# A change to a kernel

A Trainium2 kernel in raw Bass. Each change is traced through the code before it is run; then its result is given, and at the end why.

## The inputs

From the reference program:

~~~python
D_MODEL = 1024
BATCH = 1
SEQ = 512
DEPTH = 2
N_MIXERS = 2
N_RET_LAYERS = (DEPTH + 1) // 2
N_DSA_LAYERS = DEPTH // 2
D_FF = 2816
RMS_EPS = 1e-6
RET_HEADS = 4
RET_DK = D_MODEL // RET_HEADS
RET_DV = 2 * RET_DK
RET_CHUNK = 128
ROT_BASE = 10000.0
RET_IN = 2 * RET_HEADS * RET_DK + 2 * RET_HEADS * RET_DV
DSA_HEADS = 8
DSA_HEAD_DIM = D_MODEL // DSA_HEADS
DSA_Q_RANK = 256
DSA_KV_RANK = 256
IDX_HEADS = 8
IDX_DIM = 64
TOPK_MAX = 256
Q_BLOCK = 128
DSA_IN = DSA_Q_RANK + DSA_KV_RANK + IDX_DIM + IDX_HEADS
kernel_name = 'hybrid_retention_dsa_macaron'
_drawn_inputs = setup_inputs
def setup_inputs(seed: int = 0) -> dict:
    key = jax.random.key(seed)
    ks = iter(jax.random.split(key, 32))
    def w(shape, fan_in):
        return jax.random.normal(next(ks), shape, jnp.float32) * (fan_in ** -0.5)
    def gain(shape):
        return 1.0 + 0.02 * jax.random.normal(next(ks), shape, jnp.float32)
    NR, ND = N_RET_LAYERS, N_DSA_LAYERS
    return {
        'x': jax.random.normal(next(ks), (BATCH, SEQ, D_MODEL), jnp.float32),
        'norm_ffn1': gain((DEPTH, D_MODEL)),
        'w_ffn1_in': w((DEPTH, D_MODEL, 2 * D_FF), D_MODEL),
        'w_ffn1_out': w((DEPTH, D_FF, D_MODEL), D_FF),
        'norm_mix': gain((DEPTH, D_MODEL)),
        'norm_ffn2': gain((DEPTH, D_MODEL)),
        'w_ffn2_in': w((DEPTH, D_MODEL, 2 * D_FF), D_MODEL),
        'w_ffn2_out': w((DEPTH, D_FF, D_MODEL), D_FF),
        'ret_w_in': w((NR, D_MODEL, RET_IN), D_MODEL),
        'ret_w_out': w((NR, RET_HEADS * RET_DV, D_MODEL), RET_HEADS * RET_DV),
        'dsa_w_in': w((ND, D_MODEL, DSA_IN), D_MODEL),
        'dsa_q_norm': gain((ND, DSA_Q_RANK)),
        'dsa_kv_norm': gain((ND, DSA_KV_RANK)),
        'dsa_w_uq': w((ND, DSA_Q_RANK, DSA_HEADS * DSA_HEAD_DIM), DSA_Q_RANK),
        'dsa_w_qidx': w((ND, DSA_Q_RANK, IDX_HEADS * IDX_DIM), DSA_Q_RANK),
        'dsa_kidx_g': gain((ND, IDX_DIM)),
        'dsa_kidx_b': 0.02 * jax.random.normal(next(ks), (ND, IDX_DIM), jnp.float32),
        'dsa_w_uk': w((ND, DSA_KV_RANK, DSA_HEADS, DSA_HEAD_DIM), DSA_KV_RANK),
        'dsa_w_uv': w((ND, DSA_KV_RANK, DSA_HEADS, DSA_HEAD_DIM), DSA_KV_RANK),
        'dsa_w_out': w((ND, DSA_HEADS * DSA_HEAD_DIM, D_MODEL), DSA_HEADS * DSA_HEAD_DIM),
        'final_norm': gain((D_MODEL,)),
    }
def setup_inputs(seed=0):
    import zlib
    import numpy as np
    out = dict(_drawn_inputs(seed))
    spreads = {}
    factors = {'norm_ffn1': 3.043,
     'norm_ffn2': 4.071,
     'dsa_q_norm': 5.059,
     'dsa_kv_norm': 8.0,
     'dsa_kidx_g': 5.427,
     'dsa_kidx_b': 5.04,
     'final_norm': 2.95}
    for name, (base, spread) in spreads.items():
        noise = np.random.default_rng([zlib.crc32(name.encode()), seed]).standard_normal(out[name].shape)
        drawn = base * np.exp(spread * noise) if base else spread * noise
        out[name] = __import__('jax').numpy.asarray(drawn.astype(out[name].dtype))
    for name, factor in factors.items():
        out[name] = (out[name] * factor).astype(out[name].dtype)
    return out
~~~

## The kernel

This version passes the check below. Parts that the changes do not touch are left out, as marked.

~~~python
from contextlib import ExitStack
import numpy as np
import concourse.bass as bass
from concourse import mybir
P = 128
D_MODEL, SEQ, D_FF = 1024, 512, 2816
EPS = 1e-6
CHUNKS = D_MODEL // P
BLOCKS = SEQ // P
FF_TILES = D_FF // P
RET_HEADS, RET_DK, RET_DV = 4, 256, 512
ROT_BASE = 10000.0
RET_TILES = RET_HEADS * RET_DV // P
V_TILES = RET_DV // P
HEADS, HEAD_DIM = 8, 128
RANK = 256
IDX_HEADS, IDX_DIM = 8, 64
IDX_COLS = IDX_DIM + IDX_HEADS
TOP_K = min(256, SEQ // 4)
MASKED, TAKEN = -3.0e38, -3.4e38
UNSELECTED = -1.0e37
UNIT = 2048
HALF_TILES = FF_TILES // 2
OUT_UNIT = HALF_TILES * P
FFN_IN_UNITS, FFN_OUT_UNITS = FF_TILES, 2 * CHUNKS
FFN_UNITS = FFN_IN_UNITS + FFN_OUT_UNITS
RET_HEAD_UNITS = 6
RET_IN_UNITS, RET_OUT_UNITS = RET_HEADS * RET_HEAD_UNITS, CHUNKS
DSA_OUT_UNITS = 4
DSA_SIZES = [UNIT, CHUNKS * IDX_COLS, UNIT // 2, UNIT // 2, RANK // P * IDX_HEADS * IDX_DIM] \
    + [UNIT] * (3 + DSA_OUT_UNITS)
DSA_UNITS = len(DSA_SIZES)
assert DSA_UNITS % 2 == 0
SUBLAYERS = ("ffn", "ret", "ffn", "ffn", "dsa", "ffn")
UNITS_OF = {"ffn": FFN_UNITS, "ret": RET_IN_UNITS + RET_OUT_UNITS, "dsa": DSA_UNITS}
FIRST_UNIT = [sum(UNITS_OF[k] for k in SUBLAYERS[:s]) for s in range(len(SUBLAYERS) + 1)]
TILES_OF = {"ffn": FF_TILES, "ret": RET_TILES, "dsa": 0}
FIRST_TILE = [sum(TILES_OF[k] for k in SUBLAYERS[:s]) for s in range(len(SUBLAYERS) + 1)]
STATS = []
for _s, _kind in enumerate(SUBLAYERS):
    STATS.append(("norm", _s))
    if _kind == "ret":
        STATS += [("head", h) for h in range(RET_HEADS)]
STATS.append(("norm", len(SUBLAYERS)))
POOL_CHUNKS = CHUNKS // 2
FP32, FP32R = mybir.dt.float32, mybir.dt.float32r
ALU = mybir.AluOpType
ACT = mybir.ActivationFunctionType
def stat_count(which):
    return STATS.index(which) + 1
def broadcast_count(which):
    dsa = ("norm", SUBLAYERS.index("dsa"))
    return len([w for w in STATS[:stat_count(which)] if w != dsa])
def square_ops(which):
    if which == ("norm", 0):
        return 2 + 2 * POOL_CHUNKS
    return {"norm": 1 + 2 * CHUNKS, "head": V_TILES - 1}[which[0]]
def squares_before(which):
    return sum(square_ops(w) for w in STATS[:STATS.index(which)])
def hybrid_trunk_kernel(nc, x_in, w_ffn_in, w_ffn_out, w_ret_in, w_ret_out, w_dsa, w_dsa_idx,
                        gains_in, rotary_in, decay_in, out):
    with ExitStack() as ctx:
        build(nc, ctx, x_in, w_ffn_in, w_ffn_out, w_ret_in, w_ret_out, w_dsa, w_dsa_idx,
              gains_in, rotary_in, decay_in, out)
def build(nc, ctx, x_in, w_ffn_in, w_ffn_out, w_ret_in, w_ret_out, w_dsa, w_dsa_idx,
          gains_in, rotary_in, decay_in, out):
    top = (nc.sbuf_base + 63) // 64 * 64
    def place(name, width, dtype=FP32):
        nonlocal top
        t = nc.alloc_sbuf_tensor_at(name, [P, width], dtype, offset=top)
        top += (4 * width + 31) // 32 * 32
        return t
    x_res = place("x_res", CHUNKS * SEQ)
    xn_hi = place("xn_hi", CHUNKS * SEQ, FP32R)
    xn_lo = place("xn_lo", CHUNKS * SEQ, FP32R)
    w_raw = [place(f"w_raw{n}", UNIT) for n in range(2)]
    w_hi = [place(f"w_hi{n}", UNIT, FP32R) for n in range(2)]
    w_lo = [place(f"w_lo{n}", UNIT, FP32R) for n in range(2)]
    temp_at = top
    temp = place("temp", 4 * SEQ)
    r_norm = place("r_norm", SEQ)
    square = place("square", SEQ)
    square_sum = place("square_sum", SEQ)
    identity = place("identity", P)
    ones = place("ones", P)
    diagonal = place("diagonal", SEQ)
    GAINS = 7 * CHUNKS + 6
    gains = place("gains", GAINS)
    minus_half = place("minus_half", 16)
    mean_sq = place("mean_sq", BLOCKS)
    r_col = place("r_col", BLOCKS)
    head_r_col = place("head_r_col", BLOCKS)
    arena = top
    gated_hi = place("gated_hi", FF_TILES * SEQ, FP32R)
    gated_lo = place("gated_lo", FF_TILES * SEQ, FP32R)
    rot_cos = place("rot_cos", SEQ)
    rot_sin = place("rot_sin", SEQ)
    decay = place("decay", SEQ)
    after_tables = top
    top = arena
    ret_hi = place("ret_hi", RET_TILES * SEQ, FP32R)
    ret_lo = place("ret_lo", RET_TILES * SEQ, FP32R)
    q_rot = place("q_rot", 2 * SEQ)
    k_rot = place("k_rot", 2 * SEQ)
    v_tok = place("v_tok", BLOCKS * RET_DV)
    from_key = [sum(SEQ - P * i for i in range(j)) for j in range(BLOCKS + 1)]
    to_query = [sum(P * (i + 1) for i in range(b)) for b in range(BLOCKS + 1)]
    scores = place("scores", from_key[BLOCKS])
    r_head = place("r_head", SEQ)
    assert top <= arena + 8 * FF_TILES * SEQ
    top = arena
    q_heads = place("q_heads", HEADS * SEQ)
    o_hi = nc.alloc_sbuf_tensor_at("o_hi", [P, HEADS * SEQ], FP32R, offset=arena)
    k_heads = place("k_heads", HEADS * SEQ)
    v_at = top
    v_heads = place("v_heads", BLOCKS * D_MODEL)
    latents = nc.alloc_sbuf_tensor_at("latents", [P, 2 * BLOCKS * RANK], FP32, offset=v_at)
    o_lo = nc.alloc_sbuf_tensor_at("o_lo", [P, HEADS * SEQ], FP32R, offset=top)
    latent_hi = [place(f"latent_hi{n}", SEQ, FP32R) for n in range(4)]
    latent_lo = [place(f"latent_lo{n}", SEQ, FP32R) for n in range(4)]
    k_idx = place("k_idx", SEQ)
    q_idx = place("q_idx", IDX_HEADS * IDX_DIM // P * SEQ)
    idx_scores = place("idx_scores", to_query[BLOCKS])
    select_bias = place("select_bias", to_query[BLOCKS])
    probs_t = [place(f"probs_t{n}", SEQ) for n in range(3)]
    k_tok = place("k_tok", BLOCKS * IDX_DIM)
    k_twice = place("k_twice", BLOCKS * P)
    idx_w = place("idx_w", BLOCKS * IDX_HEADS)
    k_mean = place("k_mean", BLOCKS)
    sum_sq = place("sum_sq", 3 * BLOCKS)
    mean_sq3 = place("mean_sq3", 3 * BLOCKS)
    r_col3 = place("r_col3", 3 * BLOCKS)
    best8 = place("best8", 8)
    minus_max = place("minus_max", 4)
    row_sum = place("row_sum", 4)
    row_inv = place("row_inv", 4)
    bank = [ctx.enter_context(nc.psum_tensor(f"bank{n}", [P, SEQ], FP32)) for n in range(8)]
    def sem(name):
        return ctx.enter_context(nc.semaphore(name))
    x_loaded = [sem(f"x_loaded{n}") for n in range(CHUNKS // 2)]
    gains_loaded, rotary_loaded = sem("gains_loaded"), sem("rotary_loaded")
    gate0_loaded = sem("gate0_loaded")
    gate0_hi_made, gate0_lo_made = sem("gate0_hi_made"), sem("gate0_lo_made")
    x_squared, x_squares_added = sem("x_squared"), sem("x_squares_added")
    decay_loaded, decay_reloaded = sem("decay_loaded"), sem("decay_reloaded")
    raw_loaded = [sem(f"raw_loaded{n}") for n in range(2)]
    w_hi_made, w_lo_made = sem("w_hi_made"), sem("w_lo_made")
    unit_done = sem("unit_done")
    half_done = sem("half_done")
    x_updated = sem("x_updated")
    xn_hi_made, xn_lo_made = sem("xn_hi_made"), sem("xn_lo_made")
    squares_done = sem("squares_done")
    stat_done = sem("stat_done")
    mean_done = sem("mean_done")
    r_col_done = sem("r_col_done")
    diagonal_done = sem("diagonal_done")
    broadcast_done = sem("broadcast_done")
    r_ready = sem("r_ready")
    temp_filled = sem("temp_filled")
    silu_done = sem("silu_done")
    gated_done = sem("gated_done")
    gated_hi_made, gated_lo_made = sem("gated_hi_made"), sem("gated_lo_made")
    vector_step = sem("vector_step")
    rotary_scaled = sem("rotary_scaled")
    qk_done, qk_rotated = sem("qk_done"), sem("qk_rotated")
    v_scaled = sem("v_scaled")
    scores_done, scores_decayed = sem("scores_done"), sem("scores_decayed")
    ret_out_done = sem("ret_out_done")
    ret_squared = sem("ret_squared")
    consts_made = sem("consts_made")
    latents_copied, latents_squared, latents_scaled = (
        sem("latents_copied"), sem("latents_squared"), sem("latents_scaled"))
    idx_done = sem("idx_done")
    k_copied, k_centred, k_squared, k_scaled = (
        sem("k_copied"), sem("k_centred"), sem("k_squared"), sem("k_scaled"))
    mean3_done, r_col3_done = sem("mean3_done"), sem("r_col3_done")
    latents_turned, k_turned = sem("latents_turned"), sem("k_turned")
    latent_hi_made, latent_lo_made, k_idx_made = (
        sem("latent_hi_made"), sem("latent_lo_made"), sem("k_idx_made"))
    q_idx_done, q_idx_copied = sem("q_idx_done"), sem("q_idx_copied")
    dots_done, relu_done, weighted = sem("dots_done"), sem("relu_done"), sem("weighted")
    causal_done, bias_made = sem("causal_done"), sem("bias_made")
    proj_done, proj_copied = sem("proj_done"), sem("proj_copied")
    logits_done, max_done, exp_done, probs_done = (
        sem("logits_done"), sem("max_done"), sem("exp_done"), sem("probs_done"))
    probs_turned, probs_t_copied = sem("probs_turned"), sem("probs_t_copied")
    o_done, o_hi_made, o_lo_made = sem("o_done"), sem("o_hi_made"), sem("o_lo_made")
    y_done = sem("y_done")
    stored = sem("stored")
    block = ctx.enter_context(nc.Block())
    STAT_BANK = 7
    DSA_BLOCKS = range(TOP_K // P, BLOCKS)
    DOTS = [(b, hh) for b in DSA_BLOCKS for hh in range(IDX_HEADS)]
    DOT_BANKS = (4, 5, 6, 7)
    PROJ_BANKS = (0, 1, 4, 5)
    STEPS = [(b, h) for b in range(BLOCKS) for h in range(HEADS)]
    EARLY_ROUNDS, FIRST_ROUND_STEP = 2, 6
    Q_IDX_TILES = IDX_HEADS * IDX_DIM // P
    def cols(t, i, width=SEQ):
        return t[:, bass.ts(i, width)]
    def tile(t, i):
        return t[:, i * P:(i + 1) * P]
    def unit_size(u):
        for s, kind in enumerate(SUBLAYERS):
            n = u - FIRST_UNIT[s]
            if n < UNITS_OF[kind]:
                if kind == "ffn" and n >= FFN_IN_UNITS:
                    return OUT_UNIT
                return DSA_SIZES[n] if kind == "dsa" else UNIT
    def gain(norm, k):
        return gains[:, bass.ds(norm * CHUNKS + k, 1)]
    def squares_of(e):
        return cols((q_rot, k_rot)[e // 2], e % 2)
    def latent_bank(n):
        return bank[(5, 6, 2, 3)[n]]
    def scores_of(b):
        return idx_scores[:, to_query[b]:to_query[b + 1]]
    def step_bufs(i):
        keys = P * (STEPS[i][0] + 1)
        return (keys, bank[i % 3][:, :keys], cols(temp, i % 4)[:, :keys], bank[3 + i % 2][:, :keys],
                probs_t[i % 3][:, :keys], slice(i % 4, i % 4 + 1))
    def four_heads(t, q):
        part = t[:, :].rearrange("p (h t) -> p h t", h=HEADS)
        return part[:, 4 * (q % 2):4 * (q % 2) + 4, P * (q // 2):P * (q // 2 + 1)]
    def results_bank(q):
        return bank[5 + q % 3]
    @block.sync
    def _(sp):
        def load(u, source, pair=0):
            if u >= 2:
                sp.wait_ge(w_lo_made, u - 1 + 2 * pair)
            sp.dma_start(w_raw[u % 2][:, :source.shape[-1]], source).then_inc(raw_loaded[u % 2], 16)
        for s, kind in enumerate(SUBLAYERS):
            u0 = FIRST_UNIT[s]
            if kind == "ffn":
                f = SUBLAYERS[:s].count("ffn")
                first = 0
                if s == 0:
                    half = UNIT // 2
                    sp.dma_start(gains[:, :], gains_in).then_inc(gains_loaded, 16)
                    for k in range(0, CHUNKS, 2):
                        sp.dma_start(x_res[:, k * SEQ:(k + 2) * SEQ], x_in[:, k * SEQ:(k + 2) * SEQ])\
                            .then_inc(x_loaded[k // 2], 16)
                        if k == 0:
                            sp.dma_start(w_raw[0][:, :half], w_ffn_in[0][:, :half])\
                                .then_inc(gate0_loaded, 16)
                    sp.dma_start(w_raw[0][:, half:], w_ffn_in[0][:, half:]).then_inc(raw_loaded[0], 16)
                    load(1, w_ffn_in[1])
                    sp.dma_start(rot_cos[:, :], rotary_in[0]).then_inc(rotary_loaded, 16)
                    sp.dma_start(rot_sin[:, :], rotary_in[1]).then_inc(rotary_loaded, 16)
                    sp.dma_start(decay[:, :], decay_in[0]).then_inc(decay_loaded, 16)
                    first = 1
                with sp.Fori(0, FFN_IN_UNITS // 2 - first) as i:
                    for n in range(2):
                        load(u0 + 2 * first + n, w_ffn_in[2 * i + (f * FFN_IN_UNITS + 2 * first + n)], i)
                with sp.Fori(0, FFN_OUT_UNITS // 2) as i:
                    for n in range(2):
                        load(u0 + FFN_IN_UNITS + n, w_ffn_out[2 * i + (f * FFN_OUT_UNITS + n)], i)
            elif kind == "ret":
                with sp.Fori(0, RET_IN_UNITS // 2) as i:
                    for n in range(2):
                        load(u0 + n, w_ret_in[2 * i + n], i)
                with sp.Fori(0, RET_OUT_UNITS // 2) as i:
                    for n in range(2):
                        load(u0 + RET_IN_UNITS + n, w_ret_out[2 * i + n], i)
            else:
                half, idx = UNIT // 2, DSA_SIZES[1]
                sources = [w_dsa[0], w_dsa_idx[:, :idx], w_dsa[1][:, :half], w_dsa[1][:, half:],
                           w_dsa_idx[:, idx:]] + [w_dsa[n] for n in range(2, 5 + DSA_OUT_UNITS)]
                for n, source in enumerate(sources):
                    load(u0 + n, source)
        for k in range(CHUNKS):
            sp.wait_ge(y_done, k + 1)
            sp.dma_start(out[:, k, :], cols(x_res, k)).then_inc(stored, 16)
        sp.wait_ge(stored, 16 * CHUNKS)
    @block.gpsimd
    def _(pool):
        nc.gpsimd.memset(minus_half[:, :], -0.5).then_inc(consts_made, 1)
        nc.gpsimd.memset(ones[:, :], 1.0).then_inc(consts_made, 1)
        nc.gpsimd.memset(identity[:, :], 0.0).then_inc(consts_made, 1)
        pool.wait_ge(consts_made, 3)
        nc.gpsimd.affine_select(out=identity[:, :], in_=identity[:, :], compare_op=ALU.not_equal,
                                fill=1.0, base=0, pattern=[[-1, P]],
                                channel_multiplier=1).then_inc(consts_made, 1)
        def sum_norm_squares(s, chunk_ready):
            before = squares_before(("norm", s))
            nc.gpsimd.memset(square_sum[:, :], 0.0).then_inc(squares_done, 1)
            def chunk(k):
                chunk_ready(k)
                pool.wait_ge(squares_done, 2 * k + (before + 1))
                nc.gpsimd.tensor_tensor(square[:, :], cols(x_res, k), cols(x_res, k), ALU.mult)\
                    .then_inc(squares_done, 1)
                pool.wait_ge(squares_done, 2 * k + (before + 2))
                nc.gpsimd.tensor_tensor(square_sum[:, :], square_sum[:, :], square[:, :], ALU.add)\
                    .then_inc(squares_done, 1)
            if s == 0:
                for k in range(POOL_CHUNKS):
                    chunk(k)
                pool.wait_ge(x_squares_added, 2)
                pool.wait_ge(squares_done, before + 1 + 2 * POOL_CHUNKS)
                nc.gpsimd.tensor_tensor(square_sum[:, :], square_sum[:, :], cols(temp, 0), ALU.add)\
                    .then_inc(squares_done, 1)
            else:
                with pool.Fori(0, CHUNKS) as k:
                    chunk(k)
        def inverse_rms(which, to):
            pool.wait_ge(mean_done, stat_count(which))
            nc.gpsimd.tensor_tensor(to[:, :], mean_sq[:, :], minus_half[:, :BLOCKS], ALU.pow)\
                .then_inc(r_col_done, 1)
        sum_norm_squares(0, lambda k: pool.wait_ge(x_loaded[k // 2], 16))
        for s, kind in enumerate(SUBLAYERS):
            inverse_rms(("norm", s), r_col)
            if kind == "ret":
                for h in range(RET_HEADS):
                    before = squares_before(("head", h))
                    pool.wait_ge(ret_squared, V_TILES * h + 2)
                    nc.gpsimd.tensor_tensor(square_sum[:, :], squares_of(0), squares_of(1), ALU.add)\
                        .then_inc(squares_done, 1)
                    for e in range(2, V_TILES):
                        pool.wait_ge(ret_squared, V_TILES * h + e + 1)
                        pool.wait_ge(squares_done, before + e - 1)
                        nc.gpsimd.tensor_tensor(square_sum[:, :], square_sum[:, :], squares_of(e),
                                                ALU.add).then_inc(squares_done, 1)
                    if h + 1 < RET_HEADS:
                        pool.wait_ge(scores_decayed, BLOCKS * (h + 1))
                        pool.dma_start(decay[:, :], decay_in[h + 1]).then_inc(decay_reloaded, 16)
                    inverse_rms(("head", h), head_r_col)
            if kind == "dsa":
                for n, part in enumerate((slice(0, 2 * BLOCKS), slice(2 * BLOCKS, 3 * BLOCKS))):
                    pool.wait_ge(mean3_done, n + 2)
                    nc.gpsimd.tensor_tensor(r_col3[:, part], mean_sq3[:, part], minus_half[:, part],
                                            ALU.pow).then_inc(r_col3_done, 1)
                nc.gpsimd.memset(select_bias[:, :P], 0.0).then_inc(causal_done, 1)
                pool.wait_ge(causal_done, 1)
                nc.gpsimd.affine_select(out=select_bias[:, :P], in_=select_bias[:, :P],
                                        compare_op=ALU.is_ge, fill=UNSELECTED, base=0,
                                        pattern=[[-1, P]], channel_multiplier=1)\
                    .then_inc(causal_done, 1)
                for n, b in enumerate(DSA_BLOCKS):
                    pool.wait_ge(weighted, IDX_HEADS * (n + 1))
                    own = idx_scores[:, to_query[b + 1] - P:to_query[b + 1]]
                    nc.gpsimd.affine_select(out=own, in_=own, compare_op=ALU.is_ge, fill=MASKED,
                                            base=0, pattern=[[-1, P]], channel_multiplier=1)\
                        .then_inc(causal_done, 1)
            sum_norm_squares(s + 1, lambda k: pool.wait_ge(x_updated, k + (CHUNKS * s + 1)))
        inverse_rms(("norm", len(SUBLAYERS)), r_col)
    @block.scalar
    def _(act):
        copy = ACT.Copy
        def split_unit(u, pair=0):
            size = unit_size(u)
            act.wait_ge(raw_loaded[u % 2], 16 * (u // 2 + 1) + 16 * pair)
            if u >= 2:
                act.wait_ge(unit_done, u - 1 + 2 * pair)
            nc.scalar.activation(w_hi[u % 2][:, :size], w_raw[u % 2][:, :size], copy)\
                .then_inc(w_hi_made, 1)
        def stream_hi(norm, k):
            nc.scalar.activation(cols(xn_hi, k), cols(x_res, k), copy, scale=gain(norm, k))\
                .then_inc(xn_hi_made, 1)
        def copy_broadcast(which, to):
            act.wait_ge(broadcast_done, broadcast_count(which))
            nc.scalar.activation(to[:, :], bank[STAT_BANK][:, :], copy).then_inc(r_ready, 1)
        def gated_tile(count, slot, hi, index):
            gate = cols(temp, 2 * slot)
            act.wait_ge(temp_filled, count)
            nc.scalar.activation(gate, gate, ACT.Silu).then_inc(silu_done, 1)
            act.wait_ge(gated_done, count)
            nc.scalar.activation(cols(hi, index), gate, copy).then_inc(gated_hi_made, 1)
        def residual(s, d):
            act.wait_ge(x_updated, CHUNKS * s + 1 + d)
            stream_hi(s + 1, d)
        half = UNIT // 2
        act.wait_ge(gains_loaded, 16)
        for k in range(CHUNKS):
            if k % 2 == 0:
                act.wait_ge(x_loaded[k // 2], 16)
            stream_hi(0, k)
            if k == 0:
                act.wait_ge(gate0_loaded, 16)
                nc.scalar.activation(w_hi[0][:, :half], w_raw[0][:, :half], copy)\
                    .then_inc(gate0_hi_made, 1)
        act.wait_ge(raw_loaded[0], 16)
        nc.scalar.activation(w_hi[0][:, half:], w_raw[0][:, half:], copy).then_inc(w_hi_made, 1)
        for k in range(POOL_CHUNKS, CHUNKS):
            nc.scalar.activation(cols(temp, k - POOL_CHUNKS), cols(x_res, k), ACT.Square)\
                .then_inc(x_squared, 1)
        split_unit(1)
        for s, kind in enumerate(SUBLAYERS):
            u0, tile0 = FIRST_UNIT[s], FIRST_TILE[s]
            last = s == len(SUBLAYERS) - 1
            if kind == "ffn":
                def in_pair(first, pair):
                    for n in range(2):
                        step = 2 * first + n
                        split_unit(u0 + step + 2, pair)
                        if step == 0:
                            copy_broadcast(("norm", s), r_norm)
                        gated_tile(tile0 + step + 1 + 2 * pair, n, gated_hi, step + 2 * pair)
# ... lines 399 to 402 left out
                def out_tile(first, i):
                    for n in range(2):
                        if last and first == CHUNKS - 1:
                            continue
                        split_unit(u0 + FFN_IN_UNITS + 2 * first + n + 2, i)
                    if not last:
                        residual(s, first + i)
# ... lines 410 to 431 left out
                    def silu(e):
                        act.wait_ge(temp_filled, tile0 + V_TILES * h + e + 1)
                        nc.scalar.activation(cols(temp, e), cols(temp, e), ACT.Silu)\
                            .then_inc(silu_done, 1)
                    def result_hi(e):
                        n = V_TILES * h + e
                        act.wait_ge(gated_done, tile0 + n + 1)
                        nc.scalar.activation(cols(ret_hi, n), cols(temp, e), copy)\
                            .then_inc(gated_hi_made, 1)
# ... lines 441 to 459 left out
                def copy_latents(part):
                    for b in range(BLOCKS):
                        nc.scalar.activation(cols(latents, part * BLOCKS + b, RANK),
                                             bank[b][:, part * RANK:(part + 1) * RANK], copy,
                                             scale=r_col[:, b:b + 1]).then_inc(latents_copied, 1)
                def square_latents(part):
                    act.wait_ge(latents_copied, (part + 1) * BLOCKS)
                    for b in range(BLOCKS):
                        n, at = part * BLOCKS + b, 2 * part * BLOCKS + b
                        nc.scalar.activation(cols(temp, n, RANK), cols(latents, n, RANK), ACT.Square,
                                             accum_out=sum_sq[:, at:at + 1]).then_inc(latents_squared, 1)
                def latent_parts(part):
                    for n in (2 * part, 2 * part + 1):
                        act.wait_ge(latents_turned, n + 1)
                        nc.scalar.activation(latent_hi[n][:, :], latent_bank(n)[:, :], copy,
                                             scale=gains[:, 7 * CHUNKS + n:7 * CHUNKS + n + 1])\
                            .then_inc(latent_hi_made, 1)
# ... lines 477 to 526 left out
                def exps(i):
                    _, _, probs, _, _, at = step_bufs(i)
                    act.wait_ge(max_done, i + 1)
                    nc.scalar.activation(probs, probs, ACT.Exp, bias=minus_max[:, at], scale=-1.0,
                                         accum_out=row_sum[:, at]).then_inc(exp_done, 1)
                def copy_probs_t(i):
                    _, _, _, turned, to, _ = step_bufs(i)
                    act.wait_ge(probs_turned, i + 1)
                    if i >= 3:
                        act.wait_ge(o_done, i - 2)
                    nc.scalar.activation(to, turned, copy).then_inc(probs_t_copied, 1)
                def result_hi(q):
                    act.wait_ge(o_done, 4 * (q + 1))
                    nc.scalar.activation(four_heads(o_hi, q),
                                         results_bank(q)[:, :].rearrange("p (h t) -> p h t", h=4), copy)\
                        .then_inc(o_hi_made, 1)
# ... lines 543 to 557 left out
    def _(dve):
        steps = [0]
        def link(instruction):
            steps[0] += 1
            instruction.then_inc(vector_step, 1)
            dve.wait_ge(vector_step, steps[0])
        def split_unit(u, pair=0):
            size = unit_size(u)
            dve.wait_ge(w_hi_made, u + 1 + 2 * pair)
            nc.vector.tensor_tensor(w_lo[u % 2][:, :size], w_raw[u % 2][:, :size],
                                    w_hi[u % 2][:, :size].bitcast(FP32), ALU.subtract)\
                .then_inc(w_lo_made, 1)
        def stream_lo(norm, k):
            dve.wait_ge(xn_hi_made, CHUNKS * norm + 1 + k)
            nc.vector.scalar_tensor_tensor(cols(xn_lo, k), cols(x_res, k), gain(norm, k),
                                           cols(xn_hi, k).bitcast(FP32), ALU.mult, ALU.subtract)\
                .then_inc(xn_lo_made, 1)
        def mean_square(which, width):
            dve.wait_ge(stat_done, stat_count(which))
            nc.vector.tensor_scalar(mean_sq[:, :], bank[STAT_BANK][:, :BLOCKS], 1.0 / width, EPS,
                                    ALU.mult, ALU.add).then_inc(mean_done, 1)
        def spread(which, r):
            dve.wait_ge(r_col_done, stat_count(which))
            for b in range(BLOCKS):
                last = nc.vector.tensor_scalar(tile(diagonal, b), identity[:, :], r[:, b:b + 1], None,
                                               ALU.mult)
            last.then_inc(diagonal_done, 1)
        def fill_temp(slot, gate, value, factor):
            nc.vector.tensor_tensor(cols(temp, 2 * slot), gate[:, :], r_norm[:, :], ALU.mult)
            nc.vector.tensor_tensor(cols(temp, 2 * slot + 1), value[:, :], factor[:, :], ALU.mult)\
                .then_inc(temp_filled, 1)
        def gated_tile(count, slot, hi, lo, index):
            gate = cols(temp, 2 * slot)
            dve.wait_ge(silu_done, count)
            nc.vector.tensor_tensor(gate, gate, cols(temp, 2 * slot + 1), ALU.mult)\
                .then_inc(gated_done, 1)
            dve.wait_ge(gated_hi_made, count)
            nc.vector.tensor_tensor(cols(lo, index), gate, cols(hi, index).bitcast(FP32),
                                    ALU.subtract).then_inc(gated_lo_made, 1)
        def update(s, d, n, factor):
            nc.vector.scalar_tensor_tensor(cols(x_res, d), bank[4 + n][:, :], factor, cols(x_res, d),
                                           ALU.mult, ALU.add).then_inc(x_updated, 1)
# ... lines 600 to 619 left out
        for s, kind in enumerate(SUBLAYERS):
# ... lines 621 to 626 left out
                def in_pair(first, pair):
                    for n in range(2):
                        step = 2 * first + n
                        if step == 0:
                            dve.wait_ge(r_ready, broadcast_count(("norm", s)))
                        dve.wait_ge(unit_done, u0 + step + 1 + 2 * pair)
                        fill_temp(n, bank[2 * n], bank[2 * n + 1], r_norm)
                        split_unit(u0 + step + 2, pair)
                        gated_tile(tile0 + step + 1 + 2 * pair, n, gated_hi, gated_lo, step + 2 * pair)
# ... lines 636 to 639 left out
                def out_tile(d, n, pair):
                    u = u0 + FFN_IN_UNITS + 2 * d
                    at_end = last and d == CHUNKS - 1
                    if not at_end:
                        split_unit(u + 2, pair)
                    dve.wait_ge(unit_done, u + 2 + 2 * pair)
                    update(s, d + pair, n, 0.5)
                    if not at_end:
                        split_unit(u + 3, pair)
                    if not last:
                        stream_lo(s + 1, d + pair)
# ... lines 651 to 660 left out
                def rotate(to, even, odd):
                    for n, (a, b, op) in enumerate(((even, odd, ALU.subtract), (odd, even, ALU.add))):
                        nc.vector.tensor_tensor(cols(temp, 2 * n), a[:, :], rot_cos[:, :], ALU.mult)
                        link(nc.vector.tensor_tensor(cols(temp, 2 * n + 1), b[:, :], rot_sin[:, :],
                                                     ALU.mult))
                        done = nc.vector.tensor_tensor(cols(to, n), cols(temp, 2 * n),
                                                       cols(temp, 2 * n + 1), op)
                    done.then_inc(qk_rotated, 1)
# ... lines 669 to 686 left out
                    def scale_gate(e):
                        if e % 2 == 0:
                            dve.wait_ge(half_done, 2 * h + e // 2 + 1)
                        else:
                            dve.wait_ge(unit_done, u + 5 + e // 2)
                        nc.vector.tensor_tensor(cols(temp, e), bank[4 + e][:, :], r_norm[:, :], ALU.mult)\
                            .then_inc(temp_filled, 1)
                    def gate_result(e):
                        dve.wait_ge(silu_done, tile0 + V_TILES * h + e + 1)
                        steps[0] += 1
                        nc.vector.tensor_tensor(cols(temp, e), cols(temp, e), bank[e][:, :], ALU.mult)\
                            .then_inc(vector_step, 1)
                        return steps[0]
                    def norm_result(e, gated):
                        n = V_TILES * h + e
                        dve.wait_ge(vector_step, gated)
                        nc.vector.tensor_tensor(cols(temp, e), cols(temp, e), r_head[:, :], ALU.mult)\
                            .then_inc(gated_done, 1)
                        dve.wait_ge(gated_hi_made, tile0 + n + 1)
                        nc.vector.tensor_tensor(cols(ret_lo, n), cols(temp, e),
                                                cols(ret_hi, n).bitcast(FP32), ALU.subtract)\
                            .then_inc(gated_lo_made, 1)
# ... lines 709 to 724 left out
                def out_tile(d, n, pair):
                    u = u0 + RET_IN_UNITS + d
                    dve.wait_ge(unit_done, u + 1 + 2 * pair)
                    update(s, d + 2 * pair, n, 1.0)
                    split_unit(u + 2, pair)
                    stream_lo(s + 1, d + 2 * pair)
# ... lines 731 to 735 left out
            else:
                def mean_squares(part, width):
                    nc.vector.tensor_scalar(mean_sq3[:, part * BLOCKS:(part + 1) * BLOCKS],
                                            sum_sq[:, part * BLOCKS:(part + 1) * BLOCKS], 1.0 / width,
                                            EPS, ALU.mult, ALU.add).then_inc(mean3_done, 1)
                def scale_latents(part):
                    for b in range(BLOCKS):
                        at = 2 * part * BLOCKS + b
                        to = cols(latents, part * BLOCKS + b, RANK)
                        nc.vector.tensor_scalar(to, to, r_col3[:, at:at + 1], None, ALU.mult)\
                            .then_inc(latents_scaled, 1)
                def latent_parts(part):
                    for n in (2 * part, 2 * part + 1):
                        dve.wait_ge(latent_hi_made, n + 1)
                        nc.vector.scalar_tensor_tensor(latent_lo[n][:, :], latent_bank(n)[:, :],
                                                       gains[:, 7 * CHUNKS + n:7 * CHUNKS + n + 1],
                                                       latent_hi[n][:, :].bitcast(FP32), ALU.mult,
                                                       ALU.subtract).then_inc(latent_lo_made, 1)
                def choose_8(b):
                    link(nc.vector.max(best8[:, :], scores_of(b)))
                    link(nc.vector.match_replace(scores_of(b), best8[:, :], scores_of(b), TAKEN))
                def choice_to_bias(b):
                    nc.vector.tensor_scalar(select_bias[:, to_query[b]:to_query[b + 1]], scores_of(b),
                                            (MASKED + TAKEN) / 2, UNSELECTED, ALU.is_gt, ALU.mult)\
                        .then_inc(bias_made, 1)
# ... lines 761 to 812 left out
                for n, b in enumerate(DSA_BLOCKS):
                    dve.wait_ge(causal_done, n + 3)
                    for _ in range(EARLY_ROUNDS if b == last_block else TOP_K // 8):
                        choose_8(b)
                    if b != last_block:
                        choice_to_bias(b)
                        split_unit(u0 + 7 + n)
                def minimum(i):
                    b, _ = STEPS[i]
                    _, logits, probs, _, _, at = step_bufs(i)
                    if b in DSA_BLOCKS:
                        dve.wait_ge(bias_made, DSA_BLOCKS.index(b) + 1)
                    dve.wait_ge(logits_done, i + 1)
                    if i >= 4:
                        dve.wait_ge(probs_turned, i - 3)
                    nc.vector.tensor_tensor_reduce(
                        out=probs, in0=logits, in1=select_bias[:, to_query[b]:to_query[b + 1]],
                        scale=-HEAD_DIM ** -0.5, scalar=-UNSELECTED, op0=ALU.add, op1=ALU.min,
                        accum_out=minus_max[:, at]).then_inc(max_done, 1)
                def normalise(i):
                    _, _, probs, _, _, at = step_bufs(i)
                    dve.wait_ge(exp_done, i + 1)
                    link(nc.vector.reciprocal(row_inv[:, at], row_sum[:, at]))
                    nc.vector.tensor_scalar(probs, probs, row_inv[:, at], None, ALU.mult)\
                        .then_inc(probs_done, 1)
                def result_lo(q):
                    dve.wait_ge(o_hi_made, q + 1)
                    nc.vector.tensor_tensor(four_heads(o_lo, q),
                                            results_bank(q)[:, :].rearrange("p (h t) -> p h t", h=4),
                                            four_heads(o_hi, q).bitcast(FP32), ALU.subtract)\
                        .then_inc(o_lo_made, 1)
                minimum(0)
                minimum(1)
                for i in range(len(STEPS)):
                    normalise(i)
                    if i + 2 < len(STEPS):
                        minimum(i + 2)
                    rounds_done = EARLY_ROUNDS + i - FIRST_ROUND_STEP
                    if EARLY_ROUNDS <= rounds_done < TOP_K // 8:
                        choose_8(last_block)
                    elif rounds_done == TOP_K // 8:
# ... lines 854 to 879 left out
        def product(to, slot, at, hi, lo, start, stop):
            mm(to, w_hi[slot][:, at:at + P], hi, start=start, stop=False)
            mm(to, w_hi[slot][:, at:at + P], lo, start=False, stop=False)
            return mm(to, w_lo[slot][:, at:at + P], hi, start=False, stop=stop)
        def product_by_token(to, hi, lo, slot, at, width, start, stop):
            mm(to, hi, w_hi[slot][:, at:at + width], start=start, stop=False)
            mm(to, hi, w_lo[slot][:, at:at + width], start=False, stop=False)
            return mm(to, lo, w_hi[slot][:, at:at + width], start=False, stop=stop)
        def from_stream(to, slot, first_tile, ready=None):
            for k in range(CHUNKS):
                if ready is not None:
                    pe.wait_ge(xn_lo_made, ready + k + 1)
                done = product(to[:, :], slot, (first_tile + k) * P, cols(xn_hi, k), cols(xn_lo, k),
                               k == 0, k == CHUNKS - 1)
            return done
        def sum_over_features(which):
            pe.wait_ge(squares_done, squares_before(which) + square_ops(which))
            for b in range(BLOCKS):
                done = mm(bank[STAT_BANK][:, b:b + 1], tile(square_sum, b), ones[:, :1], start=True,
                          stop=True)
            done.then_inc(stat_done, 1)
        def broadcast(which):
            pe.wait_ge(diagonal_done, broadcast_count(which))
            mm(bank[STAT_BANK][:, :], ones[:, :], diagonal[:, :], start=True, stop=True)\
                .then_inc(broadcast_done, 1)
# ... lines 905 to 932 left out
                def out_tile(d, n, pair):
                    if d >= 2:
                        pe.wait_ge(x_updated, CHUNKS * s + d - 1 + pair)
                    for half in range(2):
                        pe.wait_ge(w_lo_made, u0 + FFN_IN_UNITS + 2 * d + half + 1 + 2 * pair)
                        for kk in range(HALF_TILES):
                            k = HALF_TILES * half + kk
                            if d == 0:
                                pe.wait_ge(gated_lo_made, tile0 + k + 1)
                            done = product(bank[4 + n][:, :], half, kk * P, cols(gated_hi, k),
                                           cols(gated_lo, k), k == 0, k == FF_TILES - 1)
                        done.then_inc(unit_done, 1)
# ... lines 945 to 1005 left out
                def out_tile(d, n, pair):
                    if d >= 2:
                        pe.wait_ge(x_updated, CHUNKS * s + d - 1 + pair)
                    pe.wait_ge(w_lo_made, u0 + RET_IN_UNITS + d + 1 + pair)
                    for k in range(RET_TILES):
                        if d == 0:
                            pe.wait_ge(gated_lo_made, tile0 + k + 1)
                        done = product(bank[4 + n][:, :], n, k * P, cols(ret_hi, k), cols(ret_lo, k),
                                       k == 0, k == RET_TILES - 1)
                    done.then_inc(unit_done, 1)
# ... lines 1016 to 1021 left out
                def latent_products(slot, part, k, at):
                    for b in range(BLOCKS):
                        done = product_by_token(
                            bank[b][:, part * RANK:(part + 1) * RANK], tile(xn_hi, k * BLOCKS + b),
                            tile(xn_lo, k * BLOCKS + b), slot, at, RANK, k == 0, k == CHUNKS - 1)
                    return done
                def turn_latents(part):
                    pe.wait_ge(latents_scaled, (part + 1) * BLOCKS)
                    for n in range(2):
                        for b in range(BLOCKS):
                            done = nc.tensor.transpose(tile(latent_bank(2 * part + n), b),
                                                       tile(latents, (part * BLOCKS + b) * 2 + n),
                                                       identity[:, :])
                        done.then_inc(latents_turned, 1)
# ... lines 1036 to 1105 left out
                def logits(i):
                    b, h = STEPS[i]
                    if i >= 3:
                        pe.wait_ge(max_done, i - 2)
                    mm(step_bufs(i)[1], tile(q_heads, h * BLOCKS + b),
                       k_heads[:, h * SEQ:h * SEQ + P * (b + 1)], start=True, stop=True)\
                        .then_inc(logits_done, 1)
                def turn_probs(i):
                    b, _ = STEPS[i]
                    _, _, probs, turned, _, _ = step_bufs(i)
                    pe.wait_ge(probs_done, i + 1)
                    if i >= 2:
                        pe.wait_ge(probs_t_copied, i - 1)
                    for j in range(b + 1):
                        done = nc.tensor.transpose(tile(turned, j), tile(probs, j), identity[:, :])
                    done.then_inc(probs_turned, 1)
                def results(i):
                    b, h = STEPS[i]
                    pe.wait_ge(probs_t_copied, i + 1)
                    if i % 4 == 0 and i >= 12:
                        pe.wait_ge(o_lo_made, i // 4 - 2)
                    for j in range(b + 1):
                        done = mm(tile(results_bank(i // 4), h % 4), tile(v_heads, j * HEADS + h),
                                  tile(step_bufs(i)[4], j), start=j == 0, stop=j == b)
                    done.then_inc(o_done, 1)
# ... lines 1131 to 1154 left out
def rotary_table():
    pairs = RET_DK // 2
    freq = np.float32(1.0) / np.float32(ROT_BASE) ** np.linspace(0.0, 1.0, pairs, dtype=np.float32)
    angle = (np.arange(SEQ, dtype=np.float32)[None, :] * freq.astype(np.float32)[:, None]).astype(np.float32)
    return np.stack([np.cos(angle), np.sin(angle)]).astype(np.float32)
def decay_table():
    log_gamma = np.log(1.0 - 2.0 ** (-5.0 - np.arange(RET_HEADS)))
    ahead = np.arange(SEQ)[None, :] - np.arange(P)[:, None]
    table = np.exp(np.maximum(ahead, 0)[None] * log_gamma[:, None, None]) * (ahead >= 0)[None]
    return (table * RET_DK ** -0.5).astype(np.float32)
def stationary(w):
    rows, columns = w.shape
    return w.reshape(rows // P, P, columns // P, P).transpose(2, 1, 0, 3)
def laid_out(a):
# ... lines 1169 to 1206 left out
    norms += [by_partition(np.tile(f32[n][0], 2)) for n in ("dsa_kidx_g", "dsa_kidx_b")]
# ... lines 1208 to 1220 left out
def kernel(**inputs):
    import concourse.bacc as bacc
    from concourse.bass_utils import run_bass_kernel_spmd
    nc = bacc.Bacc("TRN2", target_bir_lowering=False, num_devices=1)
    arrays = {k: np.ascontiguousarray(v) for k, v in laid_out(inputs).items()}
    args = {k: nc.dram_tensor(k, v.shape, mybir.dt.from_np(v.dtype), kind="ExternalInput").ap()
            for k, v in arrays.items()}
    out = nc.dram_tensor("out", (P, CHUNKS, SEQ), FP32, kind="ExternalOutput").ap()
    hybrid_trunk_kernel(nc, *args.values(), out)
    result = run_bass_kernel_spmd(nc, [arrays], core_ids=[0]).results[0]["out"]
    return np.ascontiguousarray(result.transpose(2, 1, 0).reshape(1, SEQ, D_MODEL))
~~~

## The check

Each version is built for the chip and then run in the instruction-level simulator with its race detector on. The run must end, and the outputs must be finite and agree with the reference within bounds. A version can fail by a data race, a semaphore race, a deadlock, NaN or inf, wrong values, a read of memory that it has not written, or a refusal by the build. The simulator fills memory that was never written with NaN and refuses most reads of bytes that still belong to an earlier tile.

## Change 1, to the kernel above

~~~diff
--- before.py
+++ after.py
@@ -194,7 +194,7 @@
     DOT_BANKS = (4, 5, 6, 7)
     PROJ_BANKS = (0, 1, 4, 5)
     STEPS = [(b, h) for b in range(BLOCKS) for h in range(HEADS)]
-    EARLY_ROUNDS, FIRST_ROUND_STEP = 2, 6
+    EARLY_ROUNDS, FIRST_ROUND_STEP = 2, 12
     Q_IDX_TILES = IDX_HEADS * IDX_DIM // P
     def cols(t, i, width=SEQ):
         return t[:, bass.ts(i, width)]
~~~

### Trace

1. The diff has one hunk with one line. `EARLY_ROUNDS, FIRST_ROUND_STEP = 2, 6` becomes `2, 12`. In the printed code `FIRST_ROUND_STEP` is read only by `rounds_done = EARLY_ROUNDS + i - FIRST_ROUND_STEP` in the Vector loop over `STEPS`. That value places `choose_8(last_block)` and the branch at `rounds_done == TOP_K // 8`. Among the objects touched are `best8`, `idx_scores`, the last block's columns of `select_bias`, and the semaphores `vector_step` and `bias_made`.

2. Constants. `TOP_K = min(256, 512 // 4) = 128`, so `TOP_K // 8 = 16`. `BLOCKS = 4`, `HEADS = 8`, so `STEPS` has 32 entries: block 0 is steps 0-7, block 1 is 8-15, block 2 is 16-23 and block 3 is 24-31. `DSA_BLOCKS = range(1, 4)`. The definition of `last_block` is left out. The printed count `EARLY_ROUNDS if b == last_block else TOP_K // 8` in the loop over `DSA_BLOCKS` lets one block defer its remaining rounds.

3. Is the number of rounds kept? With 6, `2 <= i - 4 < 16` holds for i = 6..19, which is 14 rounds; with the 2 early ones that is 16. With 12, `2 <= i - 10 < 16` holds for i = 12..25, again 14. The `elif` was reached at i = 20 and is now reached at i = 26. Since 26 is below 32, all rounds still fit in the loop. The selected set would be the same, so the count gives no value fault.

4. Do the moved rounds collide with other users of their buffers? `choose_8` calls `link` on both of its instructions, so `dve.wait_ge(vector_step, steps[0])` covers `best8` and `scores_of(b)` before the next Vector instruction. `link` counts in the order of emission, so moving the calls renumbers them consistently. Nothing in the printed attention loop reads `idx_scores` besides these rounds. That question closes on `link`.

5. Who needs the result, and when? `minimum(i)` says `if b in DSA_BLOCKS: dve.wait_ge(bias_made, DSA_BLOCKS.index(b) + 1)`. The thresholds are 1 for steps 8-15, 2 for steps 16-23 and 3 for steps 24-31. The only printed increment is in `choice_to_bias`, `.then_inc(bias_made, 1)`. Before the loop it runs for the two blocks other than `last_block`, so `bias_made` reaches 2. The third increment belongs to the branch `elif rounds_done == TOP_K // 8:`, whose body is left out; the deferred block has no other printed place for its bias.

6. The loop with the old value. Each trip issues `normalise(i)`, then `minimum(i + 2)`, then the round. Trip 20 issues `minimum(22)`, threshold 2, then the third `bias_made`. Trip 22 issues `minimum(24)`, threshold 3, already provided for. The order works, with the third `bias_made` two trips ahead of that wait.

7. The loop with the new value. Trip 0 has `rounds_done = -10` and neither branch runs. Trip 12 has `rounds_done = 2` and runs the first deferred round. Trip 21 issues `minimum(23)`, threshold 2, met, then the round with `rounds_done = 11`. Trip 22 issues `normalise(22)`, then `minimum(24)`, which waits for `bias_made >= 3`. At that point the semaphore stands at 2, and rounds for `rounds_done = 12..15` plus the branch at i = 26 are all later in this same Vector stream.

8. Can another engine supply the third increment? The gpsimd block is printed whole; it increments `causal_done` and never `bias_made`. Filling `select_bias` is Vector work in `choice_to_bias`. The waiting stream is its own producer: an engine has one instruction stream and program counter, as the Trainium skill's architecture page says, so nothing after the blocked wait on it can issue. The wait in `minimum(24)` never clears.

9. Others stop in turn. TensorE's `logits(27)` needs `max_done >= 25`, which `minimum(24)` would have given. Scalar's `exps(24)` needs `max_done >= 25` as well. Trip 23's `normalise` is never reached, so `turn_probs(23)` waits on `probs_done >= 24`, and the later `y_done` and output stores never come.

10. Remaining places: temp slots, PSUM banks, operand shapes and allocations do not depend on the constant, so legality and space are unchanged. Before trip 22 nothing unsynchronised was found. The one fault is a self-wait fixed by program order, certain on every schedule. The forecast is a deadlock on the Vector engine at `minimum(24)`.

Verdict before the run: it deadlocks (chance of passing: 3 in 100).

### Result

The version deadlocked.

~~~text
DeadlockException: Deadlock detected!
simulate(): machine quiescent with 7 timeline(s) still parked — deadlock:
  Core 0: DVE waits for an instruction of its own.
  The program has branches, so an instruction said to be still to come may never run.
  Core 0: DVE is stuck at I-3406 (EventSemaphore, just before kernel.py:828): bias_made (Sem165) is 2 and must be >= 3. DVE I-3458 (TensorScalarPtr, kernel.py:758) would add 1, but comes 36 instructions after this wait, on the same engine.
  Core 0: SP is stuck at I-375 (DMACopy, kernel.py:232): w_lo_made (Sem116) is 155 and must be >= 156. DVE I-3468 (TensorTensor, kernel.py:567) would add 1, but comes 42 instructions after I-3406, where DVE is stuck; 16 more instructions would add to it.
  Core 0: PE is stuck at I-7727 (EventSemaphore, just before kernel.py:1120): probs_done (Sem171) is 23 and must be >= 24. DVE I-3415 (TensorScalarPtr, kernel.py:836) would add 1, but comes 7 instructions after I-3406, where DVE is stuck; 8 more instructions would add to it.
  Core 0: PL is stuck at I-8666 (FusedRegOps, just before kernel.py:291): x_updated (Sem119) is 32 and must be >= 33. DVE I-3498 (TensorScalarPtr, kernel.py:598) would add 1, but comes 59 instructions after I-3406, where DVE is stuck; 11 more instructions would add to it.
  Core 0: ACT is stuck at I-1717 (Activation, kernel.py:530): max_done (Sem169) is 24 and must be >= 25. DVE I-8780 (ISA, kernel.py:828) would add 1, but comes 2 instructions after I-3406, where DVE is stuck; 7 more instructions would add to it.
~~~

## Trying a fix

Step 7 found this fault: the message's `bias_made` at 2, needing 3, is the wait of `minimum(24)`, and its supplier lies 36 instructions later on DVE. Publication must precede trip 22. Raising `EARLY_ROUNDS` supplies that while keeping the first deferred round at trip 12.

~~~diff
--- before.py
+++ after.py
@@ -195,5 +195,5 @@
     PROJ_BANKS = (0, 1, 4, 5)
     STEPS = [(b, h) for b in range(BLOCKS) for h in range(HEADS)]
-    EARLY_ROUNDS, FIRST_ROUND_STEP = 2, 12
+    EARLY_ROUNDS, FIRST_ROUND_STEP = 8, 12
     Q_IDX_TILES = IDX_HEADS * IDX_DIM // P
     def cols(t, i, width=SEQ):
~~~

Eight rounds before the loop and eight on trips 12 to 19 make 16. The branch falls on trip 20, as in the passing version, two trips before `minimum(24)`. `choose_8` waits only on its own Vector steps, so six more early rounds add no outside wait, and no space changes. The remaining risk is a left-out line that assumes the old constants. Chance of passing: 95 in 100.

The patched version passed the check.

The run confirms that eight rounds before the loop and eight on trips 12 to 19 bring the third `bias_made` ahead of `minimum(24)`; the patched version was not run on a chip. The patch cures the fault and keeps the start at trip 12. It gives up part of the overlap: six of the fourteen deferred rounds now run before the attention loop. The rounds on trips 12 to 19 stand where the passing version has them, so the later end of the rounds, at trip 25, is taken back. The left-out lines proved no obstacle in this run.

## Why change 1 failed

The deciding rule is from the code and the message: a wait cannot be met by a later instruction of its own stream. Before the change, 2 and 6 put the branch at trip 20, ahead of the first wait for the last block's bias, and that placement protected the same lines. The Trainium skill's PSUM page calls VectorE's queue strict FIFO, so a chip would hang too (not run).

The trace in hindsight. Steps 7 and 8 decided it, and they hold on the order of `minimum(24)` and the third increment.

Step 8 is false in a side remark: "Filling `select_bias` is Vector work in `choice_to_bias`". Gpsimd fills the first 128 columns with `nc.gpsimd.memset(select_bias[:, :P], 0.0)` and an `affine_select`; those increment `causal_done`, so the conclusion on `bias_made` stands.

Step 5 inferred the third increment's place from a left-out branch body. The message settles that it comes after the wait in Vector's stream. The trace named no second fault, and the patched version showed none.

To carry over. When a constant delays work interleaved in a software-pipelined loop, compute the trip on which that work signals and compare it with the trip of the first look-ahead wait (here `minimum(i + 2)`) on the same engine; keeping the total number of rounds is not enough.
